# A change to a kernel

A Trainium2 kernel in raw Bass. Each change is traced through the code before it is run; then its result is given, and at the end why.

## The inputs

From the reference program:

~~~python
D_MODEL = 1024
BATCH = 1
SEQ = 256
DEPTH = 2
HEAD_DIM = 64
ATTN_Q_HEADS = 8
ATTN_KV_HEADS = 2
ATTN_GROUP = ATTN_Q_HEADS // ATTN_KV_HEADS
ATTN_WIDTH = ATTN_Q_HEADS * HEAD_DIM
ATTN_KV_WIDTH = ATTN_KV_HEADS * HEAD_DIM
WINDOW = 128
ATTN_BLOCK = 128
RWKV_HEADS = 8
RWKV_WIDTH = RWKV_HEADS * HEAD_DIM
DECAY_LORA = 64
ICLR_LORA = 64
GATE_LORA = 128
RWKV_SIZES = (RWKV_WIDTH, RWKV_WIDTH, RWKV_WIDTH, DECAY_LORA, ICLR_LORA, GATE_LORA)
RWKV_COLS = sum(RWKV_SIZES)
RWKV_LN_EPS = 64e-5
RET_HEADS = 8
RET_WIDTH = RET_HEADS * HEAD_DIM
RET_CHUNK = 128
ROPE_BASE = 10000.0
N_BRANCH = 3
IN_SIZES = (ATTN_WIDTH, ATTN_KV_WIDTH, ATTN_KV_WIDTH, RWKV_COLS,
            RET_WIDTH, RET_WIDTH, RET_WIDTH, RET_WIDTH, N_BRANCH * D_MODEL)
IN_WIDTH = sum(IN_SIZES)
D_FF = -((-8 * D_MODEL) // (3 * 256)) * 256
NORM_EPS = 1e-6
DEPTH_2 = 1
MIX_WIDTH = D_MODEL
MLSTM_WIDTH = MIX_WIDTH // 2
MLSTM_HEADS = 4
MLSTM_HEAD_DIM = MLSTM_WIDTH // MLSTM_HEADS
MLSTM_CHUNK = 128
def setup_inputs(seed=0):
    out = dict(first_inputs(seed))
    for name, value in second_inputs(seed + 1).items():
        if name != "x":
            out[name + "_2"] = value
    return out
def setup_inputs(seed=0):
    import zlib
    import numpy as np
    out = dict(_drawn_inputs(seed))
    spreads = {}
    factors = {'attn_q_norm_g': 8.0,
     'attn_k_norm_g': 8.0,
     'attn_sinks': 29.424,
     'rwkv_w2': 8.0,
     'rwkv_k_k': 7.343,
     'rwkv_k_a': 4.51,
     'rwkv_lnx_g': 4.644,
     'rwkv_lnx_b': 4.991,
     'b_ada_2': 2.696,
     'g_mix_2': 5.49,
     'conv_qk_b_2': 34.292,
     'mlstm_norm_g_2': 8.0,
     'conv_hy_b_2': 3.012,
     'hy_freq_2': 5.851,
     'hyena_norm_g_2': 8.0,
     'g_ffn_2': 5.645,
     'g_final_2': 8.007}
    for name, (base, spread) in spreads.items():
        noise = np.random.default_rng([zlib.crc32(name.encode()), seed]).standard_normal(out[name].shape)
        drawn = base * np.exp(spread * noise) if base else spread * noise
        out[name] = jnp.asarray(drawn.astype(out[name].dtype))
    for name, factor in factors.items():
        out[name] = (out[name] * factor).astype(out[name].dtype)
    return out
~~~

## The kernel

This version passes the check below. Parts that the changes do not touch are left out, as marked.

~~~python
import math
from contextlib import ExitStack
import numpy as np
import concourse.bass as bass
import concourse.mybir as mybir
from concourse.alu_op_type import AluOpType as ALU
F32 = mybir.dt.float32
U32 = mybir.dt.uint32
F32R = mybir.dt.float32r
ACT = mybir.ActivationFunctionType
AX = mybir.AxisListType.X
P = 128
T = 256
TT = T // P
D = 1024
KD = D // P
LAYERS = 2
HD = 64
HEADS = 8
# ... lines 20 to 29 left out
B_AK, B_AV, B_R, B_K, B_V, B_LORA, B_GD, B_AQ, B_RQ, B_RK, B_RV, B_RG, B_GATE = (
    0, 1, 2, 6, 10, 14, 15, 16, 20, 24, 28, 32, 36)
RW_BLOCKS = 14
H2, DH2 = 4, 128
EXPERTS, CAP, F_E = 16, 32, 2048
IN2 = 3600
RING, SLOT = 3, 4096
# ... lines 37 to 39 left out
LAYER_SLOTS, TWO_SLOTS, EXPERT_SLOTS = 45, 12, 12
# ... lines 41 to 66 left out
BASE_LEVEL, LEVELS = 5, 7
BLOCK = 1 << BASE_LEVEL
# ... lines 69 to 71 left out
C_ID, C_ONES, C_BD, C_PERM, C_DUP, C_COS, C_SIN = 0, 128, 256, 384, 512, 768, 1024
# ... lines 73 to 78 left out
C_N = C_HALF + 2
# ... lines 80 to 82 left out
D_CS, D_CI, D_MASK, D_Z, D_SEL, D_IOTA, D_TOK, D_NT = 0, 1024, 2048, 3072, 3328, 3840, 4096, 4098
D_WORK, D_N = 3840, 4100
# ... lines 85 to 92 left out
def layer_constants():
# ... lines 94 to 98 left out
    half = HD // 2
# ... lines 100 to 158 left out
def pack_second(a):
    rows = lambda v: np.concatenate([v, np.zeros((P - v.shape[0],) + v.shape[1:], v.dtype)], axis=0)
    b = a["b_in_2"][0]
    bias = np.concatenate([b[:2048], b[2064:]])
# ... lines 163 to 168 left out
def build(nc, io):
    ctx = ExitStack()
    with ctx:
# ... lines 172 to 181 left out
        xT = sb("xT", [P, KD, T])
        hT = sb("hT", [P, KD, T])
        con = sb("con", [P, C_N])
# ... lines 185 to 189 left out
        tri = sb("tri", [P, 2 * TT * HEADS * P])
# ... lines 191 to 195 left out
        bias = sb("bias", [P, 4])
        PS = ctx.enter_context(nc.psum_tensor("PS", [P, 8, 512], F32))
        def w_(at, *dims):
            n = 1
            for d in dims:
                n *= d
            v = work[:, at:at + n]
            if len(dims) == 2:
                v = v.rearrange("p (a b) -> p a b", b=dims[1])
            if len(dims) == 3:
                v = v.rearrange("p (a b c) -> p a b c", b=dims[1], c=dims[2])
            if len(dims) == 4:
                v = v.rearrange("p (a b c d) -> p a b c d", b=dims[1], c=dims[2], d=dims[3])
            return v
        def banks(at, n, *dims):
            v = PS[:, at:at + n, :].rearrange("p a b -> p (a b)")
            if dims:
                m = 1
                for d in dims:
                    m *= d
                v = v[:, 0:m]
            if len(dims) == 2:
                v = v.rearrange("p (a b) -> p a b", b=dims[1])
            if len(dims) == 3:
                v = v.rearrange("p (a b c) -> p a b c", b=dims[1], c=dims[2])
            return v
        ident, ones, bd = con[:, C_ID:C_ID + P], con[:, C_ONES:C_ONES + P], con[:, C_BD:C_BD + P]
        perm = con[:, C_PERM:C_PERM + P]
        epsc, lnxc, onec = bias[:, 0:1], bias[:, 1:2], bias[:, 2:3]
# ... lines 225 to 232 left out
        GT, Y = w_(7168, HB, T), w_(8192, HB, T)
# ... lines 234 to 306 left out
        c2 = w_(12288, D_WORK)
        c3 = cond.rearrange("p k n -> p (k n)")[:, 0:D_N - D_WORK]
        p2 = w_(16384, P2_N)
        wrt = lora[:, 256:384].rearrange("p (k e) -> p k e", e=EXPERTS)
# ... lines 311 to 314 left out
        FILT, KF = w_(0, TT, 4, 512), w_(4096, TT, 2, 2, 512)
        HYW3, DELTA = w_(8192, 2048), w_(10240, 2048)
        YF = w_(10240, TT, 2, 512)
        TMP = w_(8192, 4, 512)
# ... lines 319 to 326 stand in the diff
        ACOL = small[:, 0:16].rearrange("p (d t h) -> p d t h", t=TT, h=H2)
        gs1, gs2 = small[:, 16:24], small[:, 24:32]
        QK2, HX2 = proj[:, 28:36, :], proj[:, 36:48, :]
        tok_high, tok_low = rounded("tok_high", "proj", 0, [TT, D]), rounded("tok_low", "proj", 49 * T, [TT, D])
        XS = proj[:, 8:24, :].rearrange("p e (k s) -> p e k s", s=CAP)
        XSE = proj[:, 24, :].rearrange("p (k s) -> p k s", s=CAP)
        PICK = rounded("pick", "proj", 25 * T, [TT, 512])
        GE = proj[:, 29, :]
        flat = lambda a: proj[:, a:a + 2, :].rearrange("p a b -> p (a b)")
        HSE, HE, HTE, YE = flat(32), flat(34), flat(36), flat(38)
        AFF = proj[0:EXPERTS, 40, :]
        DIAG = flat(42)
        LOG = proj[:, 44, 0:32].rearrange("p (t e) -> p t e", e=EXPERTS)
        VAL, IDXU, IDXF = proj[0:EXPERTS, 45, 0:32], proj[0:EXPERTS, 45, 32:64], proj[0:EXPERTS, 45, 64:96]
        REP = proj[0:EXPERTS, 46, :].rearrange("p (a r s) -> p a r s", r=4, s=CAP)
        IG = proj[:, 47, 0:32].rearrange("p (a e) -> p a e", e=EXPERTS)
        ST4 = proj[:, 47, 32:64]
        ZERO = proj[:, 48, 0:P]
        SQ2, STD2, RSTD2 = proj[:, 48:56, :], proj[:, 40, :], proj[:, 41, :]
        E2F = w_(0, 4, T)
        G_STAT = stat[:, 0:4 * TT]
        more_slots = w_(0, 4, SLOT)
        YE2 = flat(30)
        def expert_slot(m):
# ... lines 351 to 353 left out
            return tri[:, 0:SLOT] if at == RING else more_slots[:, at - RING - 1, :]
        def place_full(m):
            return place_sems[PLACES[m % RING_E]]
        def expert_full(pair, m):
            return PLACE_BASE[PLACES[m % RING_E]] + 32 * (PAIR * EXPERT_SLOTS // RING_E * pair + m // RING_E + 1)
        names2 = """two_loaded f_hid f_arg f_sin f_abs f_win f_h f_filt f_sum kf_ready kf_out
            sq2 ss2 std2 h2_ready act2 dve2 conv_ready conv_act gate_rows ln_rows rows_ready em_rows
            m_tr m_out m_s m_em m_emo m_arg m_exp m_w m_num m_h
# ... lines 362 to 368 stand in the diff
         sq2, ss2, std2, h2_ready, act2, dve2, conv_ready, conv_act, gate_rows, ln_rows, rows_ready, em_rows,
         m_tr, m_out, m_s, m_em, m_emo, m_arg, m_exp, m_w, m_num, m_h,
# ... lines 371 to 377 stand in the diff
        PLACE_BASE = [FULL2 + 32 * 5, FULL2 + 32 * 3, FULL2 + 32 * 4] + [0] * (RING_E - RING)
        def out_place(n):
            return (2, 2, 0, 0)[n]
        def out_full(n):
# ... lines 382 to 384 left out
        def second_sync(sp, load, by_rows):
            for n in range(TWO_SLOTS):
                if n < RING:
                    sp.wait_ge(block_done, BASE2 - (RING - 1 - n))
                elif n < 8:
                    sp.wait_ge(block_done, BASE2 + 2 * (n - RING + 1))
                else:
                    sp.wait_ge(block_done, BASE2 + 12 + 2 * ((n - 8) // 2))
# ... lines 393 to 396 left out
                else:
                    s, half = out_place(n - 8), n % 2
# ... lines 399 to 411 left out
            for m in range(PAIR * EXPERT_SLOTS):
                if m == 1:
                    sp.wait_ge(block_done, BASE2 + 16)
                elif m == 2:
                    sp.wait_ge(yt_ready, 4)
                elif m == 5:
                    sp.wait_ge(r_ss, 2)
                elif m == 6:
                    sp.wait_ge(block_done, BASE2 + 18)
                elif m == 7:
                    sp.wait_ge(block_done, BASE2 + 20)
                elif m >= RING_E:
                    sp.wait_ge(expert_slots, EXPERT_SLOTS + m - RING_E + 1)
                    sp.sem_inc(slot_freed, 1)
                expert_load(m // EXPERT_SLOTS, m % EXPERT_SLOTS, m)
            with sp.Fori(1, EXPERTS // PAIR - 1) as pair:
                for m in range(PAIR * EXPERT_SLOTS):
                    sp.wait_ge(expert_slots, PAIR * EXPERT_SLOTS * pair + EXPERT_SLOTS + m - RING_E + 1)
                    sp.sem_inc(slot_freed, 1)
                    expert_load(PAIR * pair + m // EXPERT_SLOTS, m % EXPERT_SLOTS, m)
            for m in range(PAIR * EXPERT_SLOTS):
                sp.wait_ge(expert_slots, EXPERT_SLOTS * (EXPERTS - PAIR) + EXPERT_SLOTS + m - RING_E + 1)
                sp.sem_inc(slot_freed, 1)
                e, n = EXPERTS - PAIR + m // EXPERT_SLOTS, m % EXPERT_SLOTS
                if e == EXPERTS - 1 and n >= 10:
                    expert_half(e, n - 10, m)
# ... lines 438 to 448 stand in the diff
            nt = nc.tensor
            def norm_sums(n, lo=0, hi=KD):
                for k in range(lo, hi):
                    if k % 2 == 0:
                        pe.wait_ge(sq2, 4 * (n - 1) + k // 2 + 1)
                    mm = nt.matmul(PS[:, 2, 0:T], ones, SQ2[:, k, :], start=(k == 0), stop=(k == KD - 1))
                if hi == KD:
                    mm.then_inc(ss2, 1)
            def four_columns(bank, src, signal):
                for b in range(4):
                    for t in range(TT):
                        c = TT * b + t
                        mm = nt.matmul(PS[:, bank, c:c + 1], src[:, b, P * t:P * (t + 1)], ones[:, 0:1], start=True, stop=True)
# ... lines 462 to 469 left out
            def product(q, weight, moving, kn, n_blocks=2, m=P, scaled=None):
                if q >= 2:
                    if q - 2 < 16:
                        pe.wait_ge(act2, q - 1)
                    else:
                        pe.wait_ge(dve2, q - 17)
                for b in range(n_blocks):
                    for k in range(kn):
                        if b == 0 and scaled is not None:
                            pe.wait_ge(h2_ready, scaled + k + 1)
                        mm = nt.matmul(PS[0:m, q % 2, T * b:T * (b + 1)], weight(b, k), moving(k), start=(k == 0), stop=(k == kn - 1))
                mm.then_inc(block_done, 1)
            def project(lo, hi, scaled=None):
                for q in range(lo, hi):
                    n, half = q // 2, q % 2
# ... lines 485 to 497 left out
            def filter_spectra(lo, hi):
                for i in range(lo, hi):
                    o, s, kt = i // 4, i // 2 % 2, i % 2
                    if i >= 4:
                        pe.wait_ge(kf_out, i - 3)
                    for t in range(TT):
                        mm = nt.matmul(PS[:, 4 + i % 4, :], CS[:, t, s, P * kt:P * (kt + 1)], FILT[:, t, 2 * o + s, :], start=(t == 0), stop=(t == 1))
                    mm.then_inc(kf_ready, 1)
# ... lines 506 to 521 left out
            def mlstm():
# ... lines 523 to 536 left out
                pe.wait_ge(conv_act, 1)
                pe.wait_ge(m_out, 3)
                for h in range(H2):
# ... lines 540 to 543 left out
                    nt.matmul(PS[:, 4, :], sel, EMR[0:H2, :, :].rearrange("p a b -> p (a b)"), start=True, stop=True).then_inc(m_em, 1)
# ... lines 545 to 558 left out
            def hyena():
                for o in range(2):
                    if o == 0:
                        pe.wait_ge(z_conv, 1)
# ... lines 563 to 571 left out
                    for kt in range(TT):
                        if kt == 1:
                            pe.wait_ge(cat_ready if o else m_h, 1 if o else H2)
# ... lines 575 to 590 left out
                    for half in range(2):
                        back(half, 2, 4)
                        back(half + 2, 2, 4).then_inc(yt_ready, 1)
# ... lines 594 to 597 left out
            def out():
# ... lines 599 to 603 left out
                def part(q, b, lo, hi):
                    for k in range(lo, hi):
                        mm = nt.matmul(PS[:, q % 2, T * b:T * (b + 1)], weight(q - 16, b, k), hT[:, k, :], start=(k == 0), stop=(k == KD - 1))
# ... lines 607 to 612 left out
                four_rows(2, 2)
                pe.wait_ge(cat_ready, 2)
                for q in (16, 17):
                    part(q, 0, 4, KD)
                    part(q, 1, 0, KD).then_inc(block_done, 1)
# ... lines 618 to 630 stand in the diff
                    for b in range(4):
                        mm = nt.transpose(PS[:, 4 + i, P * b:P * (b + 1)], hT[:, 4 * g + b, P * t:P * (t + 1)], ident)
                    mm.then_inc(tok2, 1)
                pe.wait_ge(rt_prob, 1)
                for t in range(TT):
# ... lines 636 to 648 stand in the diff
                    if k >= 4:
# ... lines 650 to 658 stand in the diff
                for kk in range(2):
                    k = 2 * (n % 4) + kk
                    for j in range(4):
                        mm = nt.matmul(PS[32 * j:32 * j + 32, 2 + n // 4, :], x(k),
                                       w[:, F_E * kk + 512 * j:F_E * kk + 512 * (j + 1)], start=(k == 0), stop=(k == KD - 1))
# ... lines 664 to 670 left out
            def down(pair, m, halves=(0, 1)):
                d, w = m % EXPERT_SLOTS - 8, expert_slot(m)
                pe.wait_ge(place_full(m), expert_full(pair, m))
# ... lines 674 to 678 left out
            def down_half(pair, m, dh):
                w = expert_slot(m)
                pe.wait_ge(place_full(m), expert_full(pair, m))
                for d in range(2, 4):
                    for c in range(4):
                        at = 512 * (4 * (d - 2) + c)
                        mm = nt.matmul(PS[32 * c:32 * c + 32, 5 - dh, :], HTE[:, P * c + 32 * d:P * c + 32 * (d + 1)],
                                       w[:, at:at + 512], start=False, stop=(d == 3))
                mm.then_inc(expert_slots, 1)
            def scatter(lo, hi):
                for b in range(lo, hi):
                    src = (YE, YE2)[b // 4]
                    mm = nt.matmul(PS[:, YB[b // 2], T * (b % 2):T * (b % 2 + 1)], src[:, P * (b % 4):P * (b % 4 + 1)], GE,
                                   start=False, stop=False, skip_group_check=True)
                mm.then_inc(scattered, 1)
            def rest(e, pair, par):
# ... lines 695 to 697 left out
                pe.wait_ge(ye_ready, 2 * e + 2)
                scatter(0, KD)
            staged = lambda k: XSE[:, k, :]
            def expert(e, pair, par):
                pe.wait_ge(xs_staged, e)
                for n in range(8):
                    hidden(staged, pair, EXPERT_SLOTS * par + n)
                rest(e, pair, par)
            def first_expert():
# ... lines 707 to 709 left out
                for n in range(4):
                    if n in (1, 2):
                        gather(2 * n + 2, 2 * n + 4)
                    pe.wait_ge(xs_out, 2 * n + 2)
# ... lines 714 to 723 stand in the diff
                pe.wait_ge(xs_staged, e)
                for n in range(8):
                    hidden(staged, pair, EXPERT_SLOTS + n)
                turned(e)
# ... lines 728 to 742 stand in the diff
                with pe.Fori(1, EXPERTS // PAIR - 1) as pair:
                    for par in range(PAIR):
                        expert(PAIR * pair + par, pair, par)
                expert(EXPERTS - 2, EXPERTS // PAIR - 1, 0)
                last_expert()
            norm_sums(1)
# ... lines 749 to 752 left out
            pe.sem_inc(expert_slots, EXPERT_SLOTS)
            norm_sums(2)
            route()
            experts()
        def second_scalar(act):
            na = nc.scalar
            def root(n):
                act.wait_ge(ss2, n)
                na.activation(STD2, PS[:, 2, 0:T], ACT.Sqrt, bias=epsc, scale=1.0 / D).then_inc(std2, 1)
            def shifted(n, shift):
                for k in range(KD):
                    act.wait_ge(h2_scaled, KD * (n - 1) + k + 1)
                    na.activation(hT[:, k, :], hT[:, k, :], ACT.Identity, bias=mod[:, shift + k:shift + k + 1]).then_inc(h2_ready, 1)
            def four_roots(n):
                act.wait_ge(r_ss, n)
                na.activation(G_STAT, PS[:, 2, 0:4 * TT], ACT.Sqrt, bias=epsc, scale=1.0 / P).then_inc(r_std, 1)
            act.wait_ge(par_loaded, 16 * LAYERS)
            act.wait_ge(lora_loaded, 16 * LAYERS)
            act.dma_start(c2, io["constants_2"][:, 0:D_WORK]).then_inc(two_loaded, 16)
            act.dma_start(c3, io["constants_2"][:, D_WORK:D_N]).then_inc(two_loaded, 16)
            act.dma_start(wrt, io["router"]).then_inc(two_loaded, 16)
# ... lines 774 to 777 left out
            def proj_out(lo, hi):
                for q in range(lo, hi):
                    act.wait_ge(block_done, BASE2 + q + 1)
                    at = IN2_BLOCKS[q // 2]
                    for b in range(2):
                        if at is None:
                            n = 2 * (q % 2) + b
                            ins = na.activation(G4[0:H2, n, :], PS[0:H2, q % 2, T * b:T * (b + 1)], ACT.Identity,
                                                bias=p2[0:H2, P2_BG + n:P2_BG + n + 1])
                        else:
                            n = at + 2 * (q % 2) + b
                            ins = na.activation(proj[:, n, :], PS[:, q % 2, T * b:T * (b + 1)], ACT.Sigmoid if at == 12 else ACT.Identity,
                                                bias=p2[:, P2_BIN + n:P2_BIN + n + 1])
                    ins.then_inc(act2, 1)
            def filter_windows(lo, hi):
                for i in range(lo, hi):
# ... lines 794 to 796 left out
                    na.activation(WIN[:, i % 2, :], DELTA[:, 512 * c:512 * (c + 1)], ACT.Exp, scale=c3[:, D_NT - D_WORK + t:D_NT - D_WORK + t + 1]).then_inc(f_win, 1)
            def filter_spectra(lo, hi):
                for i in range(lo, hi):
                    o, s, kt = i // 4, i // 2 % 2, i % 2
                    act.wait_ge(kf_ready, i + 1)
                    na.activation(KF[:, kt, o, s, :], PS[:, 4 + i % 4, :], ACT.Copy).then_inc(kf_out, 1)
            root(1)
            shifted(1, 0)
            for n in range(2):
                proj_out(n, n + 1)
                act.wait_ge(f_arg, n + 1)
                na.activation(ARG, ARG, ACT.Sin).then_inc(f_sin, 1)
            proj_out(2, 3)
            act.wait_ge(f_abs, 1)
# ... lines 811 to 825 stand in the diff
            proj_out(8, 9)
            act.wait_ge(m_tr, 2)
            na.activation(small[:, 0:16], PS[:, 5, 0:16], ACT.Copy).then_inc(m_out, 1)
            act.wait_ge(rows_ready, 2)
            na.activation(EMR[0:H2], EMR[0:H2], ACT.Exp, scale=-1.0).then_inc(em_rows, 1)
            for h in range(H2):
                act.wait_ge(m_em, h + 1)
                na.activation(EMS.rearrange("p a b -> p (a b)"), PS[:, 4, :], ACT.Copy).then_inc(m_emo, 1)
                act.wait_ge(m_arg, h + 1)
                na.activation(E2, E2, ACT.Exp).then_inc(m_exp, 1)
                proj_out(9 + 2 * h, min(11 + 2 * h, 16))
            for o in range(2):
                act.wait_ge(z_tr, o + 1)
                for t in range(TT):
                    na.activation(ZTOK[:, t, :], PS[:, 6 + t if o else (7, 0)[t], :], ACT.Copy).then_inc(z_out, 1)
                if o == 0:
                    act.wait_ge(m_h, H2)
                    na.activation(E2F, HS2, ACT.Square).then_inc(r_sq, 1)
                    four_roots(1)
# ... lines 845 to 856 stand in the diff
                act.wait_ge(xs_psum, k + 1)
                na.activation(XS[:, :, k, :], banks(4 + k % 4, 1, EXPERTS, CAP), ACT.Copy).then_inc(xs_out, 1)
            with act.Fori(0, EXPERTS) as e:
                act.wait_ge(expert_slots, EXPERT_SLOTS * e + EXPERT_SLOTS + 4)
                na.activation(HSE, PS[:, 2, :], ACT.Silu).then_inc(hs_ready, 1)
# ... lines 862 to 868 stand in the diff
            count = [0]
            def link(ins):
                count[0] += 1
                ins.then_inc(vec2, 1)
                dve.wait_ge(vec2, count[0])
            def square(n):
                x = slice(2 * n, 2 * n + 2)
                nv.tensor_tensor(SQ2[:, x, :], xT[:, x, :], xT[:, x, :], ALU.mult).then_inc(sq2, 1)
# ... lines 877 to 879 left out
            def norm(n, gain):
                root(n)
                for k in range(KD):
                    nv.scalar_tensor_tensor(hT[:, k, :], xT[:, k, :], gain[:, k:k + 1], RSTD2, ALU.mult, ALU.mult).then_inc(h2_scaled, 1)
# ... lines 884 to 911 left out
            def conv(dst, src, w, b, lo, hi, blocks):
# ... lines 913 to 924 left out
                if src == 0:
                    ins.then_inc(conv_ready, 1)
                else:
                    link(ins)
            def mlstm():
                f = G4[0:H2, 1::2, :]
# ... lines 931 to 939 stand in the diff
                link(nv.scalar_tensor_tensor(lf, f, 0.0, lf, ALU.min, ALU.subtract))
                link(nv.tensor_tensor_scan(bb[:, 0, :], zer[:, 0, :], lf[:, 0, :], 0.0, ALU.add, ALU.add))
                link(nv.tensor_tensor_scan(bb[:, 1, ::-1], zer[:, 0, :], lf[:, 1, ::-1], 0.0, ALU.add, ALU.add))
                link(nv.tensor_tensor(aa, i_, bb, ALU.subtract))
# ... lines 944 to 951 left out
                for h in range(H2):
# ... lines 953 to 966 left out
                    if h == H2 - 1:
                        dve.sem_inc(z_conv, 1)
# ... lines 969 to 976 left out
                    nv.tensor_tensor(HS2[:, h, :], NUM[:, 0, :], NUM[:, 1, :], ALU.add).then_inc(m_h, 1)
# ... lines 978 to 989 left out
            def hyena():
                z = HX2[:, 8:12, :]
                dve.wait_ge(m_h, H2)
                for o in range(2):
# ... lines 994 to 1004 left out
                    for half in range(2):
                        dve.wait_ge(yt_ready, 2 * o + half + 1)
# ... lines 1007 to 1011 left out
                        nv.tensor_tensor(zh, zh, HX2[:, 4 * o + half:4 * o + 4:2, :], ALU.mult).then_inc(z_ready2, 1)
                        dve.wait_ge(z_ready2, 2 * o + half + 1)
# ... lines 1014 to 1017 left out
                    if o == 0:
                        dve.wait_ge(act2, 16)
                        group_norm(1, HS2, P2_MN, 0, proj[:, 12:16, :])
                group_roots(2)
                group_norm(2, z, P2_HN, 4, None)
            def residual(n, signal, gate, bank):
                for b in range(2):
                    k = 2 * n + b
                    ins = nv.scalar_tensor_tensor(xT[:, k, :], PS[:, bank, T * b:T * (b + 1)], mod[:, gate + k:gate + k + 1], xT[:, k, :],
                                                  ALU.mult, ALU.add)
                ins.then_inc(signal, 1)
            def low_tokens(lo, hi):
                for i in range(lo, hi):
                    t, c = i // 2, slice(512 * (i % 2), 512 * (i % 2) + 512)
                    dve.wait_ge(tok2_out, i + 1)
                    nv.tensor_tensor(tok_low[:, t, c], PS[:, 4 + i, :], tok_high[:, t, c].bitcast(F32), ALU.subtract).then_inc(tok2_low, 1)
# ... lines 1034 to 1072 stand in the diff
                    dve.wait_ge(expert_slots, EXPERT_SLOTS * e + 8)
                    nv.tensor_scalar(XSE.rearrange("p k s -> p (k s)"), XS[:, e, :, :].rearrange("p k s -> p (k s)"), 1.0, None, ALU.mult)\
                        .then_inc(xs_staged, 1)
                def gates(e):
                    dve.wait_ge(scattered, e + 1)
                    at = bass.ts(e, 1)
                    nv.tensor_scalar(GE, iota, IG[:, 0, at], IG[:, 1, at], ALU.is_equal, ALU.mult).then_inc(ge_ready, 1)
                    dve.wait_ge(expert_slots, EXPERT_SLOTS * e + EXPERT_SLOTS + 8)
                    dve.wait_ge(hs_ready, e + 1)
                    nv.tensor_tensor(HE, HSE, PS[:, 3, :], ALU.mult).then_inc(he_ready, 1)
                def middle(e):
                    gates(e)
                    dve.wait_ge(expert_slots, EXPERT_SLOTS * e + 2 * EXPERT_SLOTS)
                    nv.tensor_copy(YE, PS[:, 5, :]).then_inc(ye_ready, 1)
                    nv.tensor_copy(YE2, PS[:, 4, :]).then_inc(ye_ready, 1)
# ... lines 1088 to 1090 left out
                with dve.Fori(1, EXPERTS - 1) as e:
                    stage(e)
                    middle(e)
                last = EXPERTS - 1
                stage(last)
                gates(last)
                dve.wait_ge(expert_slots, EXPERT_SLOTS * last + 2 * EXPERT_SLOTS - 1)
                nv.tensor_copy(YE, PS[:, 5, :]).then_inc(ye_ready, 1)
# ... lines 1099 to 1106 stand in the diff
            link(nv.scalar_tensor_tensor(gs1, mod[:, 8:16], 1.0, p2[:, P2_GMIX:P2_GMIX + KD], ALU.add, ALU.mult))
            link(nv.scalar_tensor_tensor(gs2, mod[:, 32:40], 1.0, p2[:, P2_GFFN:P2_GFFN + KD], ALU.add, ALU.mult))
            norm(1, gs1)
            filters()
            mlstm()
            hyena()
            for n in range(4):
                dve.wait_ge(block_done, BASE2 + 16 + n + 1)
                residual(n, dve2, 16, (16 + n) % 2)
                dve.wait_ge(dve2, n + 1)
                square(n)
            norm(2, gs2)
            route()
            experts()
# ... lines 1121 to 1127 stand in the diff
        def _(sp):
            def load(slot, pieces, landed=None):
                for dst, src in pieces:
                    sp.dma_start(dst, src).then_inc(ring_full[slot] if landed is None else landed, 16)
            def by_rows(w, slot, cols, place=None, landed=None):
# ... lines 1133 to 1138 left out
            for l in range(LAYERS):
                for n in range(LAYER_SLOTS):
                    if n >= RING:
                        sp.wait_ge(block_done, START + LAYER_BLOCKS * l + SLOT_DONE[n - RING])
                    else:
                        sp.wait_ge(block_done, START + LAYER_BLOCKS * l - (RING - 1 - n))
                    sp.sem_inc(slot_freed, 1)
# ... lines 1146 to 1148 left out
                    elif n < N_PROJ // 2:
                        by_rows(io["w_in"][l][:, IN_ORDER[n]:IN_ORDER[n] + 512], s, 512)
                        if l + n == 0:
                            sp.dma_start(con[:, :], io["constants"]).then_inc(con_loaded, 16)
# ... lines 1153 to 1166 left out
        def _(pool):
            pool.memset(bias[:, 0:1], EPS).then_inc(bias_set, 1)
            pool.memset(bias[:, 1:2], LNX_EPS).then_inc(bias_set, 1)
            pool.memset(bias[:, 2:3], 1.0).then_inc(bias_set, 1)
            for l in range(LAYERS):
# ... lines 1172 to 1178 left out
                pool.memset(w_(9216, 3072), 0.0).then_inc(gm_zero, 1)
# ... lines 1180 to 1191 left out
        def _(pe):
# ... lines 1193 to 1277 left out
            def norm_sums(m, lo, hi):
                for k in range(lo, hi):
                    if k % 2 == 0:
                        pe.wait_ge(sq_ready, 4 * m + k // 2 + 1)
                    mm = nt.matmul(PS[:, 2, 0:T], ones, SQ[:, k, :], start=(k == 0), stop=(k == KD - 1))
                if hi == KD:
                    mm.then_inc(ss_ready, 1)
            def project(l, lo, hi):
                for q in range(lo, hi):
                    s, half = q // 2 % RING, q % 2
# ... lines 1288 to 1388 left out
            def rwkv_levels(l):
# ... lines 1390 to 1392 left out
                for lev in range(BASE_LEVEL, LEVELS):
                    last = lev == LEVELS - 1
# ... lines 1395 to 1544 left out
            def mix(l, br, lo, hi):
                src, at, ready = ((proj, B_AQ, oa_out), (Y, 0, ob_ready), (proj, B_RQ, oc_ready))[br]
# ... lines 1547 to 1635 left out
        def _(act):
            na = nc.scalar
            def proj_out(l, lo, hi):
                for q in range(lo, hi):
                    act.wait_ge(block_done, done(l, q))
                    f = ACT.Copy
                    if 2 * q >= B_GATE:
                        f = ACT.Sigmoid
                    elif 2 * q >= B_RG:
                        f = ACT.Silu
                    na.activation(proj[:, 2 * q:2 * q + 2, :].rearrange("p a b -> p (a b)"), PS[:, bank(l, q), :], f).then_inc(act_taken, 1)
            def high_weights(l, *slots):
                for n in slots:
# ... lines 1649 to 1654 left out
                    na.activation(high(n)[:, w], ring[:, n % RING, w], ACT.Copy).then_inc(high_ready, 1)
            def norm_root(m):
                act.wait_ge(ss_ready, m + 1)
                na.activation(STD, PS[:, 2, 0:T], ACT.Sqrt, bias=epsc, scale=1.0 / D).then_inc(std_ready, 1)
# ... lines 1659 to 1662 left out
            def lora_outputs():
                for n, (dst, col) in enumerate(((X1, PL_W0), (AT, PL_A0))):
                    act.wait_ge(lora_done, n + 1)
                    for b in range(HB):
                        na.activation(dst[:, b, :], PS[:, 2 + 2 * n + b // 2, T * (b % 2):T * (b % 2 + 1)], ACT.Sigmoid,
                                      bias=par[:, col + b:col + b + 1]).then_inc(lora_out, 1)
                act.wait_ge(lora_done, 3)
                for n in range(2):
                    na.activation(GT[:, 2 * n:2 * n + 2, :].rearrange("p a b -> p (a b)"), PS[:, 6 + n, :], ACT.Copy).then_inc(lora_out, 1)
            def rwkv_prep():
                act.wait_ge(kk_ss, 1)
                na.activation(KK_STAT, PS[:, 2, 0:4 * HB], ACT.Sqrt).then_inc(kk_std, 1)
                act.wait_ge(tok_ready, 1)
                for t in range(TT):
                    na.activation(VTOK[:, t, :], PS[:, 4 + t, :], ACT.Copy).then_inc(tok_out, 1)
            def rwkv_exponentials():
                act.wait_ge(cum_ready, 2)
                na.activation(X1[:, :, :], X1[:, :, :], ACT.Exp, scale=-KAPPA).then_inc(exps_ready, 1)
                na.activation(X3[:, :, :], X2[:, :, :], ACT.Exp, scale=-KAPPA).then_inc(exps_ready, 1)
                act.wait_ge(exps_ready, 2)
                na.activation(X2[:, :, :], X2[:, :, :], ACT.Exp, scale=KAPPA).then_inc(exps_ready, 1)
                na.activation(MIDE, MID[:, :, 1], ACT.Exp, scale=-KAPPA).then_inc(exps_ready, 1)
            def rwkv_decayed():
                act.wait_ge(tok_ready, 2)
                for n in range(2):
                    na.activation(BKT[:, n, :], PS[:, 6 + n, :], ACT.Copy).then_inc(tok_out, 1)
            def rwkv_blocks_transposed(t):
                act.wait_ge(tq_ready, t + 1)
                for n in range(2):
                    g = 2 * t + n
                    na.activation(Q0[:, 4 * g:4 * g + 4, :].rearrange("p a b -> p (a b)"), PS[:, 6 + n, :], ACT.Copy).then_inc(q0_ready, 1)
            def rwkv_chunk(t):
                act.wait_ge(rhs_ready, t + 1)
                if t == 0:
                    act.dma_start(tri[:, 0:HEADS * 3 * P], io["decay"]).then_inc(dec_loaded, 16)
                for odd in range(2):
                    na.activation(RHS[:, odd::2, :], banks(6 + odd, 1, HB, HD), ACT.Copy).then_inc(rhs_out, 1)
                act.wait_ge(u_ready, t + 1)
                na.activation(U[:, :, :].rearrange("p a b -> p (a b)"), PS[:, 2, :], ACT.Copy).then_inc(u_out, 1)
                act.wait_ge(y_ready, t + 1)
                na.activation(Y[:, :, P * t:P * (t + 1)], banks(3, 1, HB, P), ACT.Copy).then_inc(y_out, 1)
            def rwkv_norm():
                act.wait_ge(vr_ready, 1)
                for t in range(TT):
                    na.activation(VRET[:, t, :], PS[:, t, :], ACT.Copy).then_inc(vr_out, 1)
# ... lines 1708 to 1806 left out
        def _(dve):
            nv = nc.vector
            count = [0]
            def link(ins):
                count[0] += 1
                ins.then_inc(vec_order, 1)
                dve.wait_ge(vec_order, count[0])
# ... lines 1814 to 1826 left out
            def square(n):
                x = slice(2 * n, 2 * n + 2)
                nv.tensor_tensor(SQ[:, x, :], xT[:, x, :], xT[:, x, :], ALU.mult).then_inc(sq_ready, 1)
# ... lines 1830 to 1913 left out
            def diagonal_blocks():
                dve.wait_ge(l_taken, GROUPS)
                for n in range(P // BLOCK):
                    c = slice(BLOCK * n, BLOCK * (n + 1))
                    src = LM[c, :, c].rearrange("p u c -> p c u").unsqueeze(2).broadcast_to([BLOCK, BLOCK, 2, TT * HEADS])
# ... lines 1919 to 2235 left out
~~~

## The check

Each version is built for the chip and then run in the instruction-level simulator with its race detector on. The run must end, and the outputs must be finite and agree with the reference within bounds. A version can fail by a data race, a semaphore race, a deadlock, NaN or inf, wrong values, a read of memory that it has not written, or a refusal by the build. The simulator fills memory that was never written with NaN and refuses most reads of bytes that still belong to an earlier tile. The race detector takes semaphore waits and drains, with what follows from them, as order. Queue order serves between TensorE's matmuls and transposes, except in the row-tile case below; on another engine it does not order a compute instruction's write after an earlier compute instruction's read, whatever the distance. It also counts as data races, when nothing orders them, two engines on one PSUM bank and 32-partition quadrant, reads included; two matmuls from different row tiles of one tiling mode into one bank and quadrant; and two Pool instructions in which different Q7 cores both read or both write the same 16 partitions, the cores being counted from each operand's start partition. A wait on an engine's compute instruction covers its earlier compute instructions. Most reads of SBUF or PSUM bytes last written under another tensor's name are refused, padding included.

## Change 1, to the kernel above

~~~diff
--- before.py
+++ after.py
@@ -319,8 +319,10 @@
         WIN = proj[:, 56:60, :].rearrange("p a b -> p (a b)").rearrange("p (a b) -> p a b", b=512)
         ZTOK = WIN
         YT_BANK = [6, 0, 7, 1]
+        OUT_ENDS = [3, 5, 7]
         E2, EMS, NUM = w_(0, 2, TT, T), w_(1024, 2, T), w_(1536, 2, T)
-        HS2, LF, BB = w_(2048, H2, T), w_(3072, 2, T), w_(3584, 2, T)
+        HS2 = w_(2048, H2, T)
+        LF, BB = (tri[:, n * 512:(n + 1) * 512].rearrange("p (a b) -> p a b", b=T) for n in range(2))
         VT2 = proj[:, 48:52, :].rearrange("p a b -> p (a b)").rearrange("p (a b) -> p a b", b=512)
         G4 = proj[:, 52:56, :]
         AA, NM, EMR, ZER = (proj[:, b:b + 2, :] for b in (0, 2, 4, 6))
@@ -362,7 +364,7 @@
             z_tr z_out u2_ready yf_ready yt_ready z_ready2 r_sq r_ss r_std r_rs r_wide cat_ready
             tok2 tok2_out tok2_low rt_logit rt_max rt_exp rt_prob rt_tr topk_done ix_ready ix_out diag_ready row_ready pick_ready xs_psum xs_out
             expert_slots xs_staged ge_ready hs_ready he_ready ht_ready ht_out ye_ready scattered
-            moe_sum vec2 out_done place6 place7 h2_scaled z_conv""".split()
+            moe_sum vec2 out_done place6 place7 h2_scaled z_conv ye_last""".split()
         again = list(L.values())
         S = {n: again[i - 1] if 0 < i <= len(again) else sem(n) for i, n in enumerate(names2)}
         (two_loaded, f_hid, f_arg, f_sin, f_abs, f_win, f_h, f_filt, f_sum, kf_ready, kf_out,
@@ -371,7 +373,7 @@
          z_tr, z_out, u2_ready, yf_ready, yt_ready, z_ready2, r_sq, r_ss, r_std, r_rs, r_wide, cat_ready,
          tok2, tok2_out, tok2_low, rt_logit, rt_max, rt_exp, rt_prob, rt_tr, topk_done, ix_ready, ix_out, diag_ready, row_ready, pick_ready, xs_psum, xs_out,
          expert_slots, xs_staged, ge_ready, hs_ready, he_ready, ht_ready, ht_out, ye_ready, scattered,
-         moe_sum, vec2, out_done, place6, place7, h2_scaled, z_conv) = (S[n] for n in names2)
+         moe_sum, vec2, out_done, place6, place7, h2_scaled, z_conv, ye_last) = (S[n] for n in names2)
         BASE2 = START + LAYERS * LAYER_BLOCKS
         FULL2 = 32 * LAYERS * LAYER_SLOTS // RING
         place_sems = ring_full + [place6, place7]
@@ -438,11 +440,11 @@
                 else:
                     expert_load(e, n, m)
             y = io["yT"].rearrange("(k p) t -> p k t", p=P)
-            for half in range(2):
-                k = slice(4 * half, 4 * half + 4)
-                sp.wait_ge(h2_ready, 2 * KD + 1 + half)
+            for n, last in enumerate(OUT_ENDS):
+                k = slice(OUT_ENDS[n - 1] + 1 if n else 0, last + 1)
+                sp.wait_ge(h2_ready, 2 * KD + 1 + n)
                 sp.dma_start(y[:, k, :], hT[:, k, :]).then_inc(out_done, 16)
-            sp.wait_ge(out_done, 32)
+            sp.wait_ge(out_done, 16 * len(OUT_ENDS))
         def second_pool(pool):
             pool.wait_ge(layer_go, LAYERS)
         def second_tensor(pe):
@@ -618,13 +620,16 @@
                 for n in (2, 3):
                     loaded(n)
                     product(16 + n, lambda b, k: weight(n, b, k), lambda k: hT[:, k, :], KD)
+            YB = [6, 7, 0, 1]
+            def zero_banks(chosen):
+                for b in chosen:
+                    mm = nt.matmul(PS[:, b, :], ZERO, con[:, 0:512], start=True, stop=False, skip_group_check=True)
+                return mm
             def route():
-                for t in range(TT):
-                    for k in range(KD):
-                        if t == 0:
-                            pe.wait_ge(h2_ready, KD + k + 1)
-                        mm = nt.matmul(PS[:, 2, EXPERTS * t:EXPERTS * (t + 1)], hT[:, k, P * t:P * (t + 1)], wrt[:, k, :],
-                                       start=(k == 0), stop=(k == KD - 1))
+                for k in range(KD):
+                    pe.wait_ge(h2_ready, KD + k + 1)
+                    for t in range(TT):
+                        mm = nt.matmul(PS[:, 2 + t, 0:EXPERTS], hT[:, k, P * t:P * (t + 1)], wrt[:, k, :], start=(k == 0), stop=(k == KD - 1))
                 mm.then_inc(rt_logit, 1)
                 for i in range(4):
                     t, g = i // 2, i % 2
@@ -636,13 +641,15 @@
                     mm = nt.transpose(PS[0:EXPERTS, 3, P * t:P * (t + 1)], LOG[:, t, :], ident)
                 mm.then_inc(rt_tr, 1)
                 pe.wait_ge(topk_done, 1)
+                pe.wait_ge(dve2, 4)
+                zero_banks(YB[2:4])
+                pe.wait_ge(diag_ready, 1)
+                nt.matmul(PS[:, 3, :], ones[0:EXPERTS, :], DIAG[0:EXPERTS, :], start=True, stop=True).then_inc(row_ready, 1)
+                pe.wait_ge(topk_done, 2)
                 for a in range(2):
                     mm = nt.matmul(PS[:, 2, EXPERTS * a:EXPERTS * (a + 1)], REP[:, a, :, :].rearrange("p a b -> p (a b)"),
                                    ident[0:EXPERTS, 0:EXPERTS], start=True, stop=True)
                 mm.then_inc(ix_ready, 1)
-                pe.wait_ge(diag_ready, 1)
-                nt.matmul(PS[:, 3, :], ones[0:EXPERTS, :], DIAG[0:EXPERTS, :], start=True, stop=True).then_inc(row_ready, 1)
-                pe.wait_ge(pick_ready, 1)
                 pe.wait_ge(tok2_low, 4)
             def gather(lo, hi):
                 for k in range(lo, hi):
@@ -650,9 +657,10 @@
                         pe.wait_ge(xs_out, k - 3)
                     for n in range(2 * TT):
                         part, t = (tok_high, tok_low)[n % 2], n // 2
+                        if k == 0 and n % 2 == 0:
+                            pe.wait_ge(pick_ready, t + 1)
                         mm = nt.matmul(PS[:, 4 + k % 4, :], part[:, t, P * k:P * (k + 1)], PICK[:, t, :], start=(n == 0), stop=(n == 2 * TT - 1))
                     mm.then_inc(xs_psum, 1)
-            YB = [6, 7, 0, 1]
             def hidden(x, pair, m):
                 n, w = m % EXPERT_SLOTS, expert_slot(m)
                 pe.wait_ge(place_full(m), expert_full(pair, m))
@@ -714,10 +722,7 @@
                     hidden(first, 0, n)
                 for n in range(4, 8):
                     hidden(first, 0, n)
-                pe.wait_ge(dve2, 4)
-                for b in YB:
-                    mm = nt.matmul(PS[:, b, :], ZERO, con[:, 0:512], start=True, stop=False, skip_group_check=True)
-                mm.then_inc(scattered, 1)
+                zero_banks(YB[0:2]).then_inc(scattered, 1)
                 rest(0, 0, 0)
             def last_expert():
                 e, pair = EXPERTS - 1, EXPERTS // PAIR - 1
@@ -728,15 +733,14 @@
                 for n in (8, 9):
                     down(pair, EXPERT_SLOTS + n)
                 down_half(pair, EXPERT_SLOTS + 10, 0)
+                down_half(pair, EXPERT_SLOTS + 11, 1)
                 pe.wait_ge(ye_ready, 2 * e + 1)
                 scatter(0, 2)
                 scatter(2, 4)
-                down_half(pair, EXPERT_SLOTS + 11, 1)
-                norm_sums(3, 0, 4)
-                pe.wait_ge(ye_ready, 2 * e + 2)
+                pe.wait_ge(ye_last, 1)
                 scatter(4, 6)
                 scatter(6, 8)
-                norm_sums(3, 4, KD)
+                norm_sums(3)
             def experts():
                 first_expert()
                 expert(1, 0, 1)
@@ -811,15 +815,15 @@
             for n in range(4):
                 filter_windows(2 * n, 2 * n + 2)
                 proj_out(3 + n, 4 + n)
-            filter_spectra(0, 4)
-            proj_out(7, 8)
-            filter_spectra(4, 8)
-            act.wait_ge(conv_ready, 1)
-            na.activation(QK2, QK2, ACT.Silu).then_inc(conv_act, 1)
             act.wait_ge(gate_rows, 1)
             na.activation(LF[0:H2], LF[0:H2], ACT.Exp, scale=-1.0).then_inc(ln_rows, 1)
             act.wait_ge(ln_rows, 1)
             na.activation(LF[0:H2], LF[0:H2], ACT.Ln, bias=onec[0:H2, :]).then_inc(ln_rows, 1)
+            filter_spectra(0, 4)
+            act.wait_ge(conv_ready, 1)
+            na.activation(QK2, QK2, ACT.Silu).then_inc(conv_act, 1)
+            proj_out(7, 8)
+            filter_spectra(4, 8)
             act.wait_ge(m_tr, 1)
             for t in range(TT):
                 na.activation(VT2[:, t, :], PS[:, 6 + t, :], ACT.Copy).then_inc(m_out, 1)
@@ -845,12 +849,13 @@
             four_roots(2)
             root(2)
             shifted(2, 24)
+            na.activation(bias[:, 3:4], onec, ACT.Exp)
+            act.wait_ge(rt_max, 1)
+            na.activation(LOG, LOG, ACT.Exp).then_inc(rt_exp, 1)
             for i in range(4):
                 t, g = i // 2, i % 2
                 act.wait_ge(tok2, i + 1)
                 na.activation(tok_high[:, t, 512 * g:512 * (g + 1)], PS[:, 4 + i, :], ACT.Copy).then_inc(tok2_out, 1)
-            act.wait_ge(rt_max, 1)
-            na.activation(LOG, LOG, ACT.Exp).then_inc(rt_exp, 1)
             act.wait_ge(ix_ready, 1)
             na.activation(IG.rearrange("p a b -> p (a b)"), PS[:, 2, 0:32], ACT.Copy).then_inc(ix_out, 1)
             for k in range(KD):
@@ -862,7 +867,12 @@
                 act.wait_ge(ht_ready, e + 1)
                 na.activation(HTE, PS[:, 4, :], ACT.Copy).then_inc(ht_out, 1)
             act.wait_ge(expert_slots, EXPERT_SLOTS * (EXPERTS + 1))
-            na.activation(YE2, PS[:, 4, :], ACT.Copy).then_inc(ye_ready, 1)
+            na.activation(YE2, PS[:, 4, :], ACT.Copy).then_inc(ye_last, 1)
+            na.activation(bias[:, 3:4], onec, ACT.Sqrt)
+            for n in range(4):
+                x = slice(2 * n, 2 * n + 2)
+                act.wait_ge(moe_sum, n + 1)
+                na.activation(SQ2[:, x, :], xT[:, x, :], ACT.Square).then_inc(sq2, 1)
             root(3)
         def second_vector(dve):
             nv = nc.vector
@@ -931,9 +941,8 @@
                 i_ = G4[0:H2, 0::2, :]
                 lf, bb, aa, nm, emr, zer = (a[0:H2] for a in (LF, BB, AA, NM, EMR, ZER))
                 dve.wait_ge(act2, 6)
+                nv.scalar_tensor_tensor(lf, f, -1.0, f, ALU.mult, ALU.max).then_inc(gate_rows, 1)
                 conv(QK2, 0, P2_CQW, P2_CQB, 0, 8, 8)
-                dve.wait_ge(kf_ready, 8)
-                nv.scalar_tensor_tensor(lf, f, -1.0, f, ALU.mult, ALU.max).then_inc(gate_rows, 1)
                 dve.wait_ge(conv_ready, 1)
                 link(nv.memset(zer, 0.0))
                 dve.wait_ge(ln_rows, 2)
@@ -1034,39 +1043,43 @@
             def route():
                 m, s = ST4[:, 0:TT], ST4[:, TT:2 * TT]
                 wide = lambda a: a.unsqueeze(2).broadcast_to([P, TT, EXPERTS])
+                nv.memset(ZERO, 0.0)
                 dve.wait_ge(rt_logit, 1)
-                lg = banks(2, 1, TT, EXPERTS)
+                lg = PS[:, 2:4, 0:EXPERTS]
                 link(nv.tensor_reduce(m, lg, AX, ALU.max))
                 nv.tensor_tensor(LOG, lg, wide(m), ALU.subtract).then_inc(rt_max, 1)
-                low_tokens(0, 2)
                 dve.wait_ge(rt_exp, 1)
                 link(nv.tensor_reduce(s, LOG, AX, ALU.add))
                 link(nv.reciprocal(s, s))
                 nv.tensor_tensor(LOG, LOG, wide(s), ALU.mult).then_inc(rt_prob, 1)
-                low_tokens(2, 4)
+                low_tokens(0, 1)
                 dve.wait_ge(rt_tr, 1)
                 link(nv.tensor_copy(AFF, PS[0:EXPERTS, 3, 0:T]))
-                for g in range(CAP // 8):
+                groups = CAP // 8
+                for g in range(groups):
                     v, ix = VAL[:, 8 * g:8 * g + 8], IDXU[:, 8 * g:8 * g + 8].bitcast(U32)
                     link(nv.max(v, AFF))
-                    link(nv.max_index(ix, v, AFF))
-                    link(nv.match_replace(AFF, v, AFF, -1.0))
+                    ins = nv.max_index(ix, v, AFF)
+                    if g < groups - 1:
+                        link(ins)
+                        ins = nv.match_replace(AFF, v, AFF, -1.0)
+                    if g == groups - 2:
+                        ins.then_inc(topk_done, 1)
+                        dve.wait_ge(topk_done, 1)
+                    else:
+                        link(ins)
                 link(nv.tensor_copy(IDXF, IDXU.bitcast(U32)))
-                for a, src in enumerate((IDXF, VAL)):
-                    ins = nv.tensor_copy(REP[:, a, :, :], src.unsqueeze(1).broadcast_to([EXPERTS, 4, CAP]))
-                    if a == 0:
-                        link(ins)
-                ins.then_inc(topk_done, 1)
                 eye = ident[0:EXPERTS, 0:EXPERTS].unsqueeze(2).broadcast_to([EXPERTS, EXPERTS, CAP])
                 nv.tensor_tensor(DIAG[0:EXPERTS, :].rearrange("p (e s) -> p e s", s=CAP), eye,
                                  IDXF.unsqueeze(1).broadcast_to([EXPERTS, EXPERTS, CAP]), ALU.mult).then_inc(diag_ready, 1)
+                for a, src in enumerate((IDXF, VAL)):
+                    ins = nv.tensor_copy(REP[:, a, :, :], src.unsqueeze(1).broadcast_to([EXPERTS, 4, CAP]))
+                ins.then_inc(topk_done, 1)
+                low_tokens(1, 4)
                 dve.wait_ge(row_ready, 1)
-                nv.memset(ZERO, 0.0)
                 for t in range(TT):
-                    ins = nv.tensor_scalar(PICK[:, t, :], PS[:, 3, :], c3[:, D_TOK - D_WORK + t:D_TOK - D_WORK + t + 1], None, ALU.is_equal)
-                    if t == 0:
-                        link(ins)
-                ins.then_inc(pick_ready, 1)
+                    nv.tensor_scalar(PICK[:, t, :], PS[:, 3, :], c3[:, D_TOK - D_WORK + t:D_TOK - D_WORK + t + 1], None, ALU.is_equal)\
+                        .then_inc(pick_ready, 1)
             def experts():
                 iota = c3[:, 0:T]
                 def stage(e):
@@ -1099,8 +1112,6 @@
                 for n, b in enumerate((6, 7, 0, 1)):
                     dve.wait_ge(scattered, EXPERTS + n + 1)
                     residual(n, moe_sum, 40, b)
-                    dve.wait_ge(moe_sum, n + 1)
-                    square(n)
             for n in range(4):
                 square(n)
             dve.wait_ge(two_loaded, 16)
@@ -1121,7 +1132,7 @@
             root(3)
             for k in range(KD):
                 ins = nv.scalar_tensor_tensor(hT[:, k, :], xT[:, k, :], p2[:, P2_GFIN + k:P2_GFIN + k + 1], RSTD2, ALU.mult, ALU.mult)
-                if k % 4 == 3:
+                if k in OUT_ENDS:
                     ins.then_inc(h2_ready, 1)
         block = ctx.enter_context(nc.Block())
         @block.sync
~~~

### Trace

1. Hunks in order.
- `OUT_ENDS = [3,5,7]`; `LF` and `BB` move from `w_(3072..)` and `w_(3584..)` to `tri[:, 0:1024]`.
- New semaphore `ye_last`.
- Sync output in three DMAs.
- PE: `YB` and `zero_banks` move up; logits go to banks 2 and 3 with k outermost; banks 0 and 1 are zeroed early; the row product comes before the REP products; `pick_ready` is split.
- First expert zeroes only banks 6 and 7. Last expert: both half downs first, `ye_last`, undivided `norm_sums(3)`.
- ACT: gate Exp/Ln moved ahead of the spectra, Silu ahead of `proj_out(7, 8)`; dummy activations into `bias[:, 3:4]`; LOG Exp before the token copies; ACT takes the final squares.
- DVE: gate_rows first and the `kf_ready` 8 wait removed; ZERO memset early; topk_done reaches 2; last match_replace dropped; squares and the `moe_sum` self-wait removed; `OUT_ENDS` increments.

2. Bytes of `LF` and `BB`. `LF` is `tri[:, 0:512]`, `BB` is `tri[:, 512:1024]`, each [P,2,256]; `tri` has 2·2·8·128 = 4096 columns. Can the expert load into `tri[:, 0:SLOT]` hit them? `PLACES` is left out. The earliest expert load, m=0, has no wait beyond the one for n=11, BASE2+14, so product 13 has finished. Product 13 waits `act2` 12, which needs `proj_out` 11. That sits in ACT's h=1 trip, after `rows_ready` 2 and `m_arg` 2. The last printed reads of lf and bb, the scans and `aa = i_ - bb`, are linked and precede the head loop. The load is ordered after them. Any BB read in 944 to 951 also precedes the loop.

3. Removed `dve.wait_ge(kf_ready, 8)`. FILT is `w_(0..4096)`, and E2, NUM and HS2 lie inside it. Could DVE overwrite FILT while PE reads it? lf itself no longer lies there. DVE's per-head writes of `E2` and `NUM` are in left-out lines, but PE's head work stands after `pe.wait_ge(m_out, 3)`, and ACT raises m_out only after `filter_spectra(4, 8)`, which waited `kf_ready` 8. `EMS` is written by ACT after that too. Per-head inputs come through these signals, so FILT is free by then. Memset of `zer` touches proj 6:8, after `conv_ready`.

4. Does the ACT reorder deadlock? ACT blocks on `gate_rows` with act2 = 7. DVE needs act2 6 and its filters, whose windows are already done. Then conv needs no ACT spectra and raises `conv_ready`. PE needs act2 6 for product 7, which is present; product 9 waits act2 8, coming after `filter_spectra(0, 4)` and Silu. Before the change, act2 was also 7 while ACT waited on spectra 0..3, so PE reaches those. Spectra 4..7 wait kf_out 1..4, supplied before `proj_out(7, 8)`. No cycle. `conv_act` now precedes the last spectra, yet PE also waits `m_out` 3 before writing bank 4, so that bank's copy is finished.

5. Logits. k=0: wait h2_ready 9, matmuls into bank 2 and bank 3, both start. k=7: h2_ready 16, stop. Two open groups are in different banks, so `first_mm` of one cannot clear the other (the Trainium skill, PSUM page: the zero region is one bank). Bank 2's previous reader, ACT's root(2), precedes `shifted`. Bank 3's earlier DVE readers precede norm(2), hence h2_scaled. `PS[:, 2:4, 0:EXPERTS]` is [P,2,16], matching `m` and LOG, with one PSUM input. LOG's transposes into bank 3 wait rt_prob.

6. ZERO. It is proj block 48, column 0:128, overlapping SQ2. Memset stands after norm(2), which waited std2 2, hence ss2 2 after PE's last SQ2 read. tok_low starts at block 49. PE first reads ZERO after topk_done 1, raised by a later DVE instruction. Banks 0 and 1 are zeroed after `dve2` 4, their last residual reads. Nothing uses banks 0 or 1 until scatter: route and gather use 2 to 7, hidden and down 2 to 5. Banks 6 and 7 are zeroed after xs_out 8. `scattered` still gains one.

7. Top-k. groups = 4. g=0,1: max, index, replace, all linked. g=2: replace raises topk_done to 1 and DVE waits for it. g=3: max linked, index linked, no replace; AFF is not read again. IDXF linked, DIAG raises diag_ready, two REP copies write disjoint halves, topk_done 2. PE: topk_done 1, zero, diag_ready, row into bank 3 (AFF's bank read is covered), topk_done 2, REP into bank 2. ACT reads bank 2 after ix_ready. The topk_done increments are from one engine, the first waited upon before the second.

8. PICK. Bank 3 is read twice by DVE; gather k=0 waits pick_ready 1 at n=0 and 2 at n=2, so PE cannot write bank 3 in `hidden` n=4 before both reads finish. Gather's banks 4..7 are protected by tok2_low 4. Low tokens: 0 before rt_tr, 1..3 later, each with tok2_out. ACT waits rt_max before copying tokens; DVE's rt_max needs only rt_logit. No cycle. Hidden n=0 into bank 2 follows xs_out 2, behind ACT's IG copy.

9. Dummy activations. `bias` has four columns; source onec is column 2. The second write is separated from the first by rt_exp → DVE → diag_ready/topk_done → PE → ix_ready → ACT. Any other use of column 3 is in left-out lines.

10. Last expert. expert_slots: 12 + 12·16 = 204; DVE waits 203 for bank 5, ACT 204 for bank 4. `down_half(...,0)` uses bank 5 and `(...,1)` bank 4, so reader and writer differ. ye_ready reaches 31 = 2·15+1; ye_last 1. Scatter b<4 reads YE, b≥4 YE2. scattered is 16 before, then 17..20, matching DVE's waits.

11. Final norm. ACT waits moe_sum n+1, squares, sq2 9..12; PE waits 8+k//2+1 = 9..12. Old ZERO and tok_low reads precede scattered. The two writers of sq2 are separated by the whole expert phase. DVE's missing self-wait: its xT reads come after std2 3, which follows all four moe_sum. Bank 2 was read by HSE's Silu earlier.

12. Outputs. h2_ready 16, then 17, 18, 19 at k=3, 5, 7; slices 0:4, 4:6, 6:8; out_done 48. `ye_last` is the 78th name, index 77, a reused layer semaphore or a fresh one; reuse follows the same expression as its neighbours, and the clearing lines are left out.

13. No fault was found. The riskiest access is DVE's early use of `tri[:, 0:1024]` against the expert load, closed by BASE2+14 through product 13's `act2` 12 wait; next is FILT, closed by `pe.wait_ge(m_out, 3)`. Residual risk is in unseen users of `tri` and of `bias[:, 3:4]`. The forecast is a pass.

Verdict before the run: it passes the check (chance of passing: 78 in 100).

### Result

The version passed the check. It also gave the right result on a Trainium2 chip.

## Why change 1 passed

A near version failed with a semaphore race:

~~~text
SemaphoreRace: Activation (I-10613) increments semaphore 196:rs_ready from 31 to 32 and is not ordered after PE (I-9834)'s wait for it >= 31, which can be met by DVE (I-12701) (incremented it to 31) and also by this update: on hardware the wait may pass after either.
~~~

From that version to this one:

~~~diff
--- before.py
+++ after.py
@@ -365,5 +365,5 @@
             tok2 tok2_out tok2_low rt_logit rt_max rt_exp rt_prob rt_tr topk_done ix_ready ix_out diag_ready row_ready pick_ready xs_psum xs_out
             expert_slots xs_staged ge_ready hs_ready he_ready ht_ready ht_out ye_ready scattered
-            moe_sum vec2 out_done place6 place7 h2_scaled z_conv""".split()
+            moe_sum vec2 out_done place6 place7 h2_scaled z_conv ye_last""".split()
         again = list(L.values())
         S = {n: again[i - 1] if 0 < i <= len(again) else sem(n) for i, n in enumerate(names2)}
@@ -374,5 +374,5 @@
          tok2, tok2_out, tok2_low, rt_logit, rt_max, rt_exp, rt_prob, rt_tr, topk_done, ix_ready, ix_out, diag_ready, row_ready, pick_ready, xs_psum, xs_out,
          expert_slots, xs_staged, ge_ready, hs_ready, he_ready, ht_ready, ht_out, ye_ready, scattered,
-         moe_sum, vec2, out_done, place6, place7, h2_scaled, z_conv) = (S[n] for n in names2)
+         moe_sum, vec2, out_done, place6, place7, h2_scaled, z_conv, ye_last) = (S[n] for n in names2)
         BASE2 = START + LAYERS * LAYER_BLOCKS
         FULL2 = 32 * LAYERS * LAYER_SLOTS // RING
@@ -738,5 +738,5 @@
                 scatter(0, 2)
                 scatter(2, 4)
-                pe.wait_ge(ye_ready, 2 * e + 2)
+                pe.wait_ge(ye_last, 1)
                 scatter(4, 6)
                 scatter(6, 8)
@@ -868,5 +868,5 @@
                 na.activation(HTE, PS[:, 4, :], ACT.Copy).then_inc(ht_out, 1)
             act.wait_ge(expert_slots, EXPERT_SLOTS * (EXPERTS + 1))
-            na.activation(YE2, PS[:, 4, :], ACT.Copy).then_inc(ye_ready, 1)
+            na.activation(YE2, PS[:, 4, :], ACT.Copy).then_inc(ye_last, 1)
             na.activation(bias[:, 3:4], onec, ACT.Sqrt)
             for n in range(4):
~~~

The edit moves `down_half(pair, EXPERT_SLOTS + 11, 1)` ahead of `pe.wait_ge(ye_ready, 2 * e + 1)`. Before the move, that half stood after the wait, so `expert_slots` could reach 204, and free ACT's YE2 copy, only once PE had passed. Now 204 can arrive while PE still waits for 31.

At that point `ye_ready` stands at 30. DVE's copy of `YE`, gated at 203, should supply the 31. In the near version ACT's copy of `YE2` also ended in `.then_inc(ye_ready, 1)`, so either engine's increment could make 31. PE could then begin `scatter(0, 2)` on `YE` before DVE had written it.

The message fits: Activation raises the semaphore from 31 to 32, DVE raised it to 31, and PE waits for 31. It prints the name `rs_ready`; that this is `ye_ready` under the reused layer name is likely, from the expression that builds `S` and from the values.

This version ends the ACT copy in `.then_inc(ye_last, 1)` and waits with `pe.wait_ge(ye_last, 1)` before `scatter(4, 6)`. Now only DVE can supply the 31. The rule behind the message: a later increment that can also meet a wait must be ordered after that wait or after the increments that the wait counted. Wrong values from the near version on a chip are not run.

The trace in hindsight. Step 10 decided it: expert_slots 12 + 12·16 = 204, waits 203 and 204, "ye_ready reaches 31 = 2·15+1; ye_last 1" and scattered 17 to 20 all recount. It recorded the two separate counters but did not say why they are separate once both half downs precede the wait, and step 13 ranked `tri` and `FILT` as riskiest instead. The pass settles the doubts about `tri`, `bias[:, 3:4]` and the reused semaphore. Steps 2, 3, 9 and 12 rested partly on left-out lines: `PLACES`, most of the per-head DVE writes, other users of column 3, and the semaphore clearing.

To carry over. When a reorder lets two engines' increments of one semaphore arrive while a third engine still waits for the lower value, check that only the intended producer can supply that value, or that each producer has its own semaphore.
